# A change to a kernel

A Trainium2 kernel in Tile. Each change is traced through the code before it is run; then its result is given, and at the end why.

## The inputs

From the reference program:

~~~python
D_MODEL = 1024
BATCH = 1
SEQ = 256
DEPTH = 1
CTX_LEN = 256
GRID_W = 64
POOL_WINDOWS = (2, 4, 8, 16)
POOL_GROUPS = len(POOL_WINDOWS)
POOL_GROUP_DIM = 128
POOL_WIDTH = POOL_GROUPS * POOL_GROUP_DIM
GLA_HEADS = 4
GLA_DK = D_MODEL // 2
GLA_DV = D_MODEL
GLA_HK = GLA_DK // GLA_HEADS
GLA_HV = GLA_DV // GLA_HEADS
GLA_GATE_RANK = 16
GLA_GATE_NORMALIZER = 16.0
GLA_CHUNK = 64
N_BRANCHES = 2
IN_WIDTHS = (POOL_WIDTH, GLA_DK, GLA_DK, GLA_DV, GLA_DV, N_BRANCHES * D_MODEL, 2 * GLA_GATE_RANK)
IN_SPLITS = tuple(int(s) for s in np.cumsum(IN_WIDTHS)[:-1])
D_IN = int(sum(IN_WIDTHS))
N_GROUPS = 4
EXPERTS_PER_GROUP = 8
N_EXPERTS = N_GROUPS * EXPERTS_PER_GROUP
TOP_K_IN_GROUP = 2
D_EXPERT = D_MODEL // 2
MOD_CHUNKS = 6
EPS = 1e-6
DEPTH_2 = 2
HEAD_DIM = 64
N_MIXERS = 2
MOBA_HEADS = 16
MOBA_BLOCK = 256
MOBA_TOPK = 3
MOBA_Q_CHUNK = 32
DIL_GROUPS = ((128, 1), (512, 4), (2048, 16))
DIL_HEADS_PER_GROUP = 4
DIL_HEADS = DIL_HEADS_PER_GROUP * len(DIL_GROUPS)
def setup_inputs(seed=0):
    out = dict(first_inputs(seed))
    for name, value in second_inputs(seed + 1).items():
        if name != "x":
            out[name + "_2"] = value
    return out
def setup_inputs(seed=0):
    import zlib
    import numpy as np
    out = dict(_drawn_inputs(seed))
    spreads = {}
    factors = {'c_ctx': 3.33,
     'norm1_g': 3.456,
     'gla_a2_f': 3.613,
     'gla_a2_b': 3.747,
     'gla_onorm_g': 6.762,
     'pool_scale': 3.187,
     'router_grp_b': 64.0,
     'router_exp_b': 64.0,
     'norm2_g': 8.0}
    for name, (base, spread) in spreads.items():
        noise = np.random.default_rng([zlib.crc32(name.encode()), seed]).standard_normal(out[name].shape)
        drawn = base * np.exp(spread * noise) if base else spread * noise
        out[name] = jnp.asarray(drawn.astype(out[name].dtype))
    for name, factor in factors.items():
        out[name] = (out[name] * factor).astype(out[name].dtype)
    return out
~~~

## The kernel

This version passes the check below. Parts that the changes do not touch are left out, as marked.

~~~python
import math
import numpy as np
import concourse.bass as bass
import concourse.tile as tile
from concourse import mybir
from concourse.bass import ds
F32 = mybir.dt.float32
F32R = mybir.dt.float32r
I32 = mybir.dt.int32
U8 = mybir.dt.uint8
AF = mybir.ActivationFunctionType
OP = mybir.AluOpType
AX = mybir.AxisListType
P = 128
D = 1024
S = 256
NT = 2
KT = 8
NE = 32
CAP = 64
DE = 512
EPS = 1e-6
LN_EPS = 1e-5
ALPHA2 = (2.0 * 2) ** 0.25
NEG = -1.0e30
POOL_WINDOWS = (2, 4, 8, 16)
DIL_GROUPS = ((128, 1), (512, 4), (2048, 16))
C_ID, C_LT, C_ONE, C_SEL = 0, 1, 2, 3
C_TF, C_TB, C_RF, C_RB, C_XF, C_XB, C_O16, C_POOL = 4, 5, 6, 7, 8, 9, 10, 11
N_KEEP, N_CONST = 4, 15
# ... lines 31 to 33 left out
    same = (s // 64) == (t // 64)
# ... lines 35 to 73 left out
    return dict(cst=z.reshape(P, -1), rope=rope.reshape(P, -1), msk=msk.reshape(P, -1), iota=iota)
def build(tc, I, out, dbg=None):
# ... lines 76 to 78 left out
    def dump(name, ap):
        if name in dbg:
            nc.gpsimd.dma_start(dbg[name], ap)
    with ExitStack() as top:
        consts = top.enter_context(tc.tile_pool(name="consts", bufs=1))
        psum = top.enter_context(tc.tile_pool(name="psum", bufs=4, space=bass.MemoryType.PSUM))
        small = top.enter_context(tc.tile_pool(name="small", bufs=2))
        main = top.enter_context(tc.tile_pool(name="main", bufs=1))
        ring = top.enter_context(tc.tile_pool(name="ring", bufs=3))
        nc.scalar.preload_act_table_set("natural_log_exp_and_others")
        def PS(tag="ps"):
            return psum.tile([P, 512], F32, name=tag, tag=tag)
        def T2():
            return small.tile([P, 512], F32, name="t2", tag="t2", bufs=5)
        rings = [ring]
        rcount = [0]
        def raw_tile():
            pool = rings[rcount[0] % len(rings)]
            rcount[0] += 1
            return pool.tile([P, 4, 512], F32, name="raw", tag="raw")
        def load_w(w2d, n0, n, kt=KT, into=None):
            tiles = []
            for k0 in range(0, kt, 4):
                kk = min(4, kt - k0)
                t = into.pop(0) if into else raw_tile()
                nc.sync.dma_start(t[:, :kk, :n],
                                  w2d[k0 * P:(k0 + kk) * P, n0:n0 + n].rearrange("(j p) f -> p j f", p=P))
                tiles.append((t, kk))
            return tiles
        keep = consts.tile([P, N_KEEP, P], F32, name="keep")
        vec = consts.tile([94, P], F32, name="vec")
        vecT = consts.tile([P, 94], F32, name="vecT")
        ident = keep[:, C_ID]
        cst_in = I['cst'].rearrange("p (a b) -> p a b", b=P)
        x = main.tile([P, NT, D], F32, name="x")
        nc.sync.dma_start(vec, I['vec'])
        nc.sync.dma_start(keep, cst_in[:, :N_KEEP])
        nc.sync.dma_start(x, I['x'][0].rearrange("(m p) d -> p m d", p=P))
        pv = PS()
        nc.tensor.transpose(pv[:, :94], vec, ident[:94, :94])
        nc.vector.tensor_copy(vecT, pv[:, :94])
        V_C, V_N1, V_N2, V_BM, V_PS, V_ON, V_FN = 0, 16, 24, 32, 80, 84, 86
        def sigm(o, src):
            nc.scalar.activation(o, src, AF.Exp, scale=-1.0)
            nc.scalar.activation(o, o, AF.Ln, bias=1.0)
            nc.scalar.activation(o, o, AF.Exp, scale=-1.0)
        epst = consts.tile([P, 2], F32, name="epst")
        nc.vector.memset(epst[:, 0:1], EPS)
        nc.vector.memset(epst[:, 1:2], LN_EPS)
        def rsqrt(z, ms, eps, between=None):
            n = ms.shape[-1]
            y = small.tile([P, n], F32, name="rsy", tag="rsy")
            t = small.tile([P, n], F32, name="rst", tag="rst")
# ... lines 132 to 141 left out
            nc.vector.scalar_tensor_tensor(z, t, 1.5, y, op0=OP.add, op1=OP.mult)
        ad = ExitStack()
        adp = ad.enter_context(tc.tile_pool(name="adp", bufs=1, side="right"))
        cpad = adp.tile([P, KT, 32], F32, name="cpad")
        nc.vector.memset(cpad, 0.0)
        sg = small.tile([P, 16], F32, name="sg")
# ... lines 148 to 151 left out
        selrow = adp.tile([P, P], F32, name="selrow")
        nc.vector.tensor_copy(selrow, keep[:, C_SEL, 0:1].to_broadcast([P, P]))
        w_mod = I['w_mod'][0]
        def adaln_chunk(i, tiles=None):
            pt = PS()
            for h, (t, kk) in enumerate(tiles or load_w(w_mod, i * 512, 512)):
                for j in range(kk):
                    nc.tensor.matmul(pt[32 * j:32 * j + 32], cpad[:, 4 * h + j], t[:, j], start=(h == 0), stop=(h == 1),
                                     tile_position=(0, 32 * j), skip_group_check=True)
            part = T2()
            nc.scalar.activation(part, pt, AF.Copy)
            return part
        modT = consts.tile([P, 4, 8, 2], F32, name="modT")
        def adaln_T(slot, i, tiles=None):
            part = adaln_chunk(i, tiles)
            h = i % 2
            pp = PS()
            for b in range(4):
                nc.tensor.matmul(pp[:, 2 * b:2 * b + 2], part[:, b * P:(b + 1) * P], keep[:, C_SEL, 0:128:64],
                                 start=True, stop=True, skip_group_check=True)
            nc.vector.tensor_tensor(modT[:, slot, 4 * h:4 * h + 4], pp[:, :8].rearrange("p (b t) -> p b t", t=2),
                                    vecT[:, V_BM + 4 * i:V_BM + 4 * i + 4, None].to_broadcast([P, 4, 2]), op=OP.add)
        def adaln_bc(dst, i):
            d = dst[:, (i % 2) * 512:(i % 2) * 512 + 512]
            nc.sync.dma_start(d, I['b_mod'][0][None, i * 512:(i + 1) * 512].to_broadcast([P, 512]))
            part = adaln_chunk(i)
            pp = PS()
            nc.tensor.matmul(pp, selrow, part, start=True, stop=True)
            nc.vector.tensor_tensor(d, pp, d, op=OP.add)
        def sq_sum(acc, src):
            nc.scalar.activation(T2(), src, AF.Square, accum_out=acc)
        def rms(z, sh):
            ms = small.tile([P, 2], F32, name="ms", tag="ms")
            y = small.tile([P, 1], F32, name="rsy", tag="rsy")
            t = small.tile([P, 1], F32, name="rst", tag="rst")
            nc.vector.tensor_scalar(ms[:, 0:1], sh[:, 0:1], EPS * D, None, op0=OP.add)
            nc.vector.tensor_scalar(ms[:, 1:2], ms[:, 0:1], 1.0 / D, None, op0=OP.mult)
            nc.scalar.activation(y, sh[:, 1:2], AF.Ln, scale=1.0 / D, bias=ms[:, 1:2])
            nc.scalar.activation(y, y, AF.Exp, scale=-0.5)
            nc.vector.tensor_scalar(t, sh[:, 1:2], ms[:, 0:1], -0.5 / D, op0=OP.add, op1=OP.mult)
            nc.vector.scalar_tensor_tensor(t, y, y, t, op0=OP.mult, op1=OP.mult)
            nc.vector.scalar_tensor_tensor(z, t, 1.5, y, op0=OP.add, op1=OP.mult)
        def split2(hi, lo, src):
            nc.scalar.activation(hi, src, AF.Copy)
            nc.vector.tensor_tensor(lo, src, hi.bitcast(F32), op=OP.subtract)
        def hi_lo():
            t = split.tile([P, 2, 2, 512], F32R, name="wsp", tag="wsp")
            return t[:, 0], t[:, 1]
        class Chunk:
            def __init__(self, w2d, n0, n=512, kt=KT, into=()):
                self.wp, self.n, self.into = [], n, list(into)
                self.todo = [t[:, j0:min(j0 + 2, kk), :n] for t, kk in load_w(w2d, n0, n, kt) for j0 in range(0, kk, 2)]
            def split(self, count=None):
                for _ in range(len(self.todo) if count is None else count):
                    w = self.todo.pop(0)
                    jj = w.shape[1]
                    hi, lo = (t[:, :jj, :self.n] for t in (self.into.pop(0) if self.into else hi_lo)())
                    split2(hi, lo, w)
                    self.wp += [(hi[:, j], lo[:, j]) for j in range(jj)]
                return self.wp
        def pieces(w2d, n0, n, kt=KT):
            return Chunk(w2d, n0, n, kt).split()
        in_order = lambda: tc.manual_schedule(engines={nc.tensor.engine, nc.scalar.engine, nc.vector.engine})
        def mmB(ps, xh, xl, m, wp, n=512, first=True, last=True, k0=0):
            sl = slice(m * P, (m + 1) * P)
            e = len(wp) - 1
            for k, (hi, lo) in enumerate(wp):
                nc.tensor.matmul(ps[:, :n], xh[:, k0 + k, sl], hi, start=(first and k == 0), stop=False)
                nc.tensor.matmul(ps[:, :n], xh[:, k0 + k, sl], lo, start=False, stop=False)
                nc.tensor.matmul(ps[:, :n], xl[:, k0 + k, sl], hi, start=False, stop=(last and k == e))
        def mmA(ps, xh, xl, wp, n=512, k0=0, kt=None):
            nf = (n + P - 1) // P
            mw_ = min(n, P)
            kt = kt or len(wp)
            for k, (hi, lo) in enumerate(wp, k0):
                for f in range(nf):
                    p = ps[f // 2][:mw_, (f % 2) * S:(f % 2) * S + S]
                    fs = slice(f * P, f * P + mw_)
                    a, z = (k == 0 and f % 2 == 0), k == kt - 1
                    nc.tensor.matmul(p, hi[:, fs], xh[:, k], start=a, stop=False, skip_group_check=True)
                    nc.tensor.matmul(p, hi[:, fs], xl[:, k], start=False, stop=False, skip_group_check=True)
                    nc.tensor.matmul(p, lo[:, fs], xh[:, k], start=False, stop=z, skip_group_check=True)
        def denseB(w2d, n0, n, ms, kt=KT):
            wp = pieces(w2d, n0, n, kt)
            ps = [PS("mm") for _ in ms]
            for p, (xh, xl, m) in zip(ps, ms):
                mmB(p, xh, xl, m, wp, n)
            return ps
        def pairB(wps, ms):
            ps = []
            for xh, xl, m in ms:
                ps.append([PS("mm") for _ in wps])
                for p, wp in zip(ps[-1], wps):
                    mmB(p, xh, xl, m, wp)
            return ps
        def to_T(src, nk, ev):
            for k in range(0, nk, 2):
                pt = PS()
                for kk in range(min(2, nk - k)):
                    for m in range(NT):
                        nc.tensor.transpose(pt[:, kk * S + m * P:kk * S + (m + 1) * P], src(m, k + kk), ident)
                ev(k, min(2, nk - k), pt)
        def ev_scaled(hi, lo, col):
            def ev(k, n, pt):
                for kk in range(n):
                    v = pt[:, kk * S:(kk + 1) * S]
                    nc.scalar.activation(hi[:, k + kk], v, AF.Copy, scale=col(k + kk))
                    nc.vector.scalar_tensor_tensor(lo[:, k + kk], v, col(k + kk), hi[:, k + kk].bitcast(F32),
                                                   op0=OP.mult, op1=OP.subtract)
            return ev
        def ev_plain(hi, lo):
            def ev(k, n, pt):
                split2(hi[:, k:k + n], lo[:, k:k + n], pt[:, :n * S].rearrange("p (k s) -> p k s", s=S))
            return ev
        def affine_split(hi, lo, src, sc, bi, ks=range(KT)):
            for k in ks:
                t = fp.tile([P, S], F32, name="aff", tag="aff", bufs=3)
                nc.vector.tensor_scalar(t, src[:, k], sc[:, k:k + 1], bi[:, k:k + 1], op0=OP.mult, op1=OP.add)
                split2(hi[:, k], lo[:, k], t)
        with ExitStack() as b1:
            rp = b1.enter_context(tc.tile_pool(name="rp", bufs=1, side="right"))
            split = b1.enter_context(tc.tile_pool(name="split", bufs=4, side="right"))
            r2st = ExitStack()
            fa = r2st.enter_context(tc.tile_pool(name="fa", bufs=1))
            g2b = r2st.enter_context(tc.tile_pool(name="g2p", bufs=1)).tile([P, D], F32, name="g2b")
            fst = ExitStack()
            fp = fst.enter_context(tc.tile_pool(name="fp", bufs=1))
            R1h, R1l = (rp.tile([P, KT, S], F32R, name=n) for n in ("R1h", "R1l"))
            R2h, R2l = (rp.tile([P, KT, S], F32R, name=n) for n in ("R2h", "R2l"))
            cst = fp.tile([P, N_CONST - N_KEEP, P], F32, name="cst")
            FA = fa.tile([P, 2048], F32, name="FA")
            XA = [fa.tile([P, D], F32, name=f"XA{i}") for i in range(NT)]
            F = [fp.tile([P, 2048], F32, name=f"F{i}") for i in range(6)]
            gt = [[FA[:, m * D:(m + 1) * D] for m in range(NT)], XA]
            KG = fa.tile([P, D], F32, name="KG")
            QD = fp.tile([P, 2048], F32, name="QD")
            def f3(t, a=NT):
                return t.rearrange("p (a b) -> p a b", a=a)
            a2 = XA[0][0:33].rearrange("p (d f) -> p d f", d=2)
            ctx = f3(F[0])
            xn, xnT, cnT = f3(F[1]), f3(F[2], KT), f3(F[3], KT)
            sc1 = fp.tile([P, 2, KT], F32, name="sc1")
            w_in = I['w_in'][0]
            early = [t.rearrange("p (j f) -> p j f", j=4) for t in (F[4], F[5], QD, FA)]
            wm = {i: load_w(w_mod, i * 512, 512, into=early) for i in (2, 0)}
            pq, pkx = [PS("mm"), PS("mm")], [PS("mm"), PS("mm")]
            def norm_T(src, dst, dT):
                for m in range(NT):
                    sh = small.tile([P, 2], F32, name="ssh", tag="ssh")
                    z = small.tile([P, 1], F32, name="rsz", tag="rsz")
                    for n in range(2):
                        sq_sum(sh[:, n:n + 1], src[:, m, n * 512:(n + 1) * 512])
                    rms(z, sh)
                    nc.vector.tensor_scalar(dst[:, m], src[:, m], z, None, op0=OP.mult)
                def ev(k, n, pt):
                    nc.scalar.activation(dT[:, k:k + n], pt[:, :n * S].rearrange("p (k s) -> p k s", s=S), AF.Copy)
                to_T(lambda m, k: dst[:, m, k * P:(k + 1) * P], KT, ev)
            def modulated(hi, lo, dT, t, h):
                hs = slice(4 * h, 4 * h + 4)
                nc.vector.scalar_tensor_tensor(sc1[:, t, hs], modT[:, 0, hs, t], 1.0, vecT[:, V_N1 + 4 * h:V_N1 + 4 * h + 4],
                                               op0=OP.add, op1=OP.mult)
                affine_split(hi, lo, dT, sc1[:, t], modT[:, 1, :, t], range(4 * h, 4 * h + 4))
            norm_T(x, xn, xnT)
            wlh = fp.tile([P, KT, 32], F32R, name="wlh")
            wll = fp.tile([P, KT, 32], F32R, name="wll")
            wk = []
            for h in range(2):
                adaln_T(0, 2 + h, wm.get(2 + h))
                if h:
                    wk += pieces(w_in[:512], 1024, 512, 4)
                    mmA(pkx, R1h, R1l, wk, kt=KT)
                adaln_T(1, h, wm.get(h))
                modulated(R1h, R1l, xnT, 0, h)
                mmA(pq, R1h, R1l, pieces(w_in[512 * h:512 * h + 512], 512, 512, 4), k0=4 * h, kt=KT)
            wl = T2()[:, :KT * 32].rearrange("p (k f) -> p k f", k=KT)
            nc.sync.dma_start(wl, w_in[:, 5632:5664].rearrange("(k p) f -> p k f", p=P))
            split2(wlh, wll, wl)
            wk += pieces(w_in[512:], 1024, 512, 4)
            mmA(pkx, R1h, R1l, wk[4:], k0=4, kt=KT)
            nc.sync.dma_start(ctx, I['ctx'][0].rearrange("(m p) d -> p m d", p=P))
            nc.sync.dma_start(cst, cst_in[:, N_KEEP:])
            nc.sync.dma_start(a2, I['a2'].rearrange("p (d f) -> p d f", d=2))
            norm_T(ctx, ctx, cnT)
            for h in range(2):
                modulated(R2h, R2l, cnT, 1, h)
            X = [(R1h, R1l, 0), (R1h, R1l, 1)]
            C = [(R2h, R2l, 0), (R2h, R2l, 1)]
            lrT = fp.tile([33, 2, S], F32, name="lrT")
            nc.vector.memset(lrT[32:33], 1.0)
            wlp = [(wlh[:, k], wll[:, k]) for k in range(KT)]
            la = [[None, None] for _ in range(4)]
            LA = [F[0], F[1]]
            def log_rates(t, xh, xl):
                pl = PS()
                mmA([pl], xh, xl, wlp, 32)
                nc.vector.tensor_copy(lrT[:32, t], pl[:32, :S])
                for m in range(NT):
                    for d in range(2):
                        pz = PS()
                        nc.tensor.matmul(pz, lrT[:, t, m * P:(m + 1) * P], a2[:, d], start=True, stop=True)
                        e = T2()
                        i = m * 2 + d
                        dst = LA[t][:, i * 512:(i + 1) * 512]
# ... lines 355 to 363 left out
            dec = fp.tile([P, 2, 4, 4], F32, name="dec")
            kinv = [f3(F[4], 2)[:, d].rearrange("p (h s) -> p h s", h=4) for d in range(2)]
            krx = [[F[5][:, (m * 2 + d) * 512:(m * 2 + d + 1) * 512] for d in range(2)] for m in range(NT)]
            qdec = [f3(QD, 2)[:, d].rearrange("p (h s) -> p h s", h=4) for d in range(2)]
            SS = F[4]
            def Sb(d, h):
                return SS[:, (d * 4 + h) * 256:(d * 4 + h + 1) * 256]
            log_rates(1, R1h, R1l)
            gbc = KG
            adaln_T(2, 8)
            log_rates(0, R2h, R2l)
            for i in range(2):
                nc.scalar.activation(kT[:, 2 * i:2 * i + 2], pkx[i].rearrange("p (h s) -> p h s", h=2), AF.Copy)
            for d in range(2):
                for m in range(NT):
                    pc = PS()
                    for h in range(4):
                        nc.tensor.matmul(pc[:, h * P:(h + 1) * P], la[2 + m][d][:, h * P:(h + 1) * P],
                                         cst[:, -N_KEEP + C_TF + d], start=True, stop=True, skip_group_check=True)
                    ms = slice(m * P, (m + 1) * P)
                    en = T2()
                    nc.scalar.activation(ecum[d][:, :, ms], pc.rearrange("p (h s) -> p h s", h=4), AF.Exp)
                    nc.scalar.activation(en, pc, AF.Exp, scale=-1.0)
                    nc.vector.tensor_tensor(kinv[d][:, :, ms], en.rearrange("p (h s) -> p h s", h=4), kT[:, :, ms], op=OP.mult)
                nc.vector.tensor_copy(dec[:, d], ecum[d][:, :, 63::64] if d == 0 else ecum[d][:, :, 0::64])
                for i in range(2):
                    nc.vector.scalar_tensor_tensor(qdec[d][:, 2 * i:2 * i + 2], pq[i].rearrange("p (h s) -> p h s", h=2),
                                                   128 ** -0.5, ecum[d][:, 2 * i:2 * i + 2], op0=OP.mult, op1=OP.mult)
            for m in range(NT):
# ... lines 393 to 395 left out
                for d in range(2):
                    pr = PS()
                    nc.tensor.matmul(pr, cst[:, -N_KEEP + C_RF + d], la[2 + m][d], start=True, stop=True)
                    e = T2()
                    nc.scalar.activation(e, pr, AF.Exp)
                    nc.vector.tensor_tensor(krx[m][d], e, pkt, op=OP.mult)
# ... lines 402 to 416 left out
            mk = fp.tile([P, 2, P], U8, name="mk")
# ... lines 418 to 438 left out
            oss = fp.tile([P, 2, NT, 2], F32, name="oss")
            ors = fp.tile([P, 2, NT, 2], F32, name="ors")
            og = f3(F[2])
            for hp in range(2):
# ... lines 443 to 452 left out
                for m in range(NT):
                    po.append(PS("mm"))
                    for hh in range(2):
                        h = 2 * hp + hh
# ... lines 457 to 478 left out
                for m in range(NT):
                    for hh in range(2):
                        junk = fp.tile([P, 256], F32, name="aff", tag="aff", bufs=3)
# ... lines 482 to 485 left out
                for m in range(NT):
                    for hh in range(2):
                        h = 2 * hp + hh
                        nc.vector.tensor_scalar(og[:, m, h * 256:(h + 1) * 256], po[m][:, hh * 256:(hh + 1) * 256],
                                                ors[:, hp, m, hh:hh + 1], None, op0=OP.mult)
            gg = f3(QD)
            for h in range(2):
                pg = denseB(w_in, 2560 + h * 512, 512, X)
                for m in range(NT):
                    sgm = T2()
                    hs = slice(h * 512, (h + 1) * 512)
                    sigm(sgm, pg[m])
                    nc.vector.tensor_tensor(sgm, sgm, pg[m], op=OP.mult)
                    nc.gpsimd.tensor_tensor(og[:, m, hs], og[:, m, hs], sgm, op=OP.mult)
                adaln_bc(gbc, 4 + h)
                adaln_bc(g2b, 10 + h)
            u = f3(F[0])[:, :, :512]
            pu = denseB(w_in, 0, 512, X)
            for m in range(NT):
                nc.scalar.activation(u[:, m], pu[m], AF.Copy)
            plT = F[5][:, :1024].rearrange("p (g s) -> p g s", g=4)
            pw = fp.tile([P, 4, P], F32, name="pw")
            nc.sync.dma_start(pw, I['pool_w'][0].rearrange("g c e -> c g e"))
            yph, ypl = R2h[:, 0:4], R2l[:, 0:4]
            for g in range(4):
                pp = PS()
                for m in range(NT):
                    nc.tensor.matmul(pp[:, m * P:(m + 1) * P], u[:, m, g * P:(g + 1) * P], cst[:, -N_KEEP + C_POOL + g],
                                     start=True, stop=True, skip_group_check=True)
                nc.scalar.activation(plT[:, g], pp[:, :S], AF.Copy)
                py = PS()
                nc.tensor.matmul(py[:, :S], pw[:, g], plT[:, g], start=True, stop=True)
                ev_scaled(yph, ypl, lambda k: vecT[:, V_PS + k:V_PS + k + 1])(g, 1, py)
            for i in range(4):
                pg = denseB(w_in, 3584 + i * 512, 512, X)
                for m in range(NT):
                    sigm(gt[i // 2][m][:, (i % 2) * 512:(i % 2 + 1) * 512], pg[m])
            to_T(lambda m, k: og[:, m, k * P:(k + 1) * P], KT,
                 ev_scaled(R1h, R1l, lambda k: vecT[:, V_ON + k % 2:V_ON + k % 2 + 1]))
            for h in range(2):
                py = denseB(I['w_pool_br'][0], h * 512, 512, [(yph, ypl, 0), (yph, ypl, 1)], kt=4)
                for m in range(NT):
                    dst = gt[0][m][:, h * 512:(h + 1) * 512]
                    nc.vector.tensor_tensor(dst, py[m], dst, op=OP.mult)
            fst.close()
            rtp = r2st.enter_context(tc.tile_pool(name="rtp", bufs=1))
            ring2 = r2st.enter_context(tc.tile_pool(name="ring2", bufs=6))
            lo2 = b1.enter_context(tc.tile_pool(name="lo2", bufs=4))
            rings[:] = [ring2] * 6 + [ring] * 3
            rcount[0] = 0
            rw = rtp.tile([P, KT, 36], F32, name="rw")
            rb = rtp.tile([1, 36], F32, name="rb")
            iota = rtp.tile([P, 64], F32, name="iota")
            nc.gpsimd.dma_start(rw, I['rw'].rearrange("(k p) g -> p k g", p=P))
            nc.gpsimd.dma_start(rb, I['rb'])
            nc.gpsimd.dma_start(iota, I['iota'])
            sc2 = rtp.tile([P, KT], F32, name="sc2")
            sh2 = rtp.tile([P, KT], F32, name="sh2")
            nc.vector.scalar_tensor_tensor(sc2, modT[:, 2, :, 0], 1.0, vecT[:, V_N2:V_N2 + 8], op0=OP.add, op1=OP.mult)
            nc.vector.tensor_copy(sh2, modT[:, 3, :, 0])
            rws = rtp.tile([P, KT, 36], F32, name="rws")
            nc.vector.tensor_tensor(rws, rw, sc2[:, :, None].to_broadcast([P, KT, 36]), op=OP.mult)
            pb = PS()
            for k in range(KT):
                nc.tensor.matmul(pb[:36, 0:1], rw[:, k], sh2[:, k:k + 1], start=(k == 0), stop=(k == KT - 1))
            lbb = T2()[:36, :P]
            nc.vector.tensor_copy(lbb, pb[:36, 0:1].to_broadcast([36, P]))
            pb = PS()
            nc.tensor.matmul(pb[:, :36], lbb, ident[:36, :36], start=True, stop=False)
            nc.tensor.matmul(pb[:, :36], keep[0:1, C_ONE], rb, start=False, stop=True)
            lbias = rtp.tile([P, 36], F32, name="lbias")
            nc.vector.tensor_copy(lbias, pb[:, :36])
            w32 = rtp.tile([P, 32], F32, name="w32")
            w64 = rtp.tile([P, 32], F32, name="w64")
            nc.vector.tensor_scalar(w32, iota[:, 0:32], -1.0, 33.0, op0=OP.mult, op1=OP.add)
            nc.vector.tensor_scalar(w64, w32, 32.0, None, op0=OP.add)
            rt = lambda name, *shape: rtp.tile([P, NT] + list(shape), F32, name=name)
            A, rk, cmb, cmo = rt("A", NE), rt("rk", NE), rt("cmb", NE), rt("cmo", NE)
            L, Lm, s8, gm, rs2 = rt("rL", 36), rt("rLm", NE), rt("s8", 8), rt("gm", 1), rt("rs2", 1)
            def gated(h, m, py):
                a, b = (gt[i][m][:, h * 512:(h + 1) * 512] for i in range(2))
                nc.vector.tensor_tensor(b, py, b, op=OP.mult)
                nc.vector.tensor_tensor(a, a, b, op=OP.add)
            def mix_T(m, h):
                pt = PS()
                for k in range(4):
                    nc.tensor.transpose(pt[:, k * P:(k + 1) * P], gt[0][m][:, h * 512 + k * P:h * 512 + (k + 1) * P], ident)
                ks, ts = slice(4 * h, 4 * h + 4), slice(m * P, (m + 1) * P)
                split2(R2h[:, ks, ts], R2l[:, ks, ts], pt.rearrange("p (k s) -> p k s", k=4))
            xT = [t.rearrange("p (k s) -> p k s", k=KT) for t in XA]
            ssx = [rtp.tile([P, 4], F32, name=f"ssx{m}") for m in range(NT)]
            pl = {}
            def add_x(m, c0, n, py):
                cs = slice(c0, c0 + n)
                t = T2()[:, :n]
                nc.vector.tensor_tensor(t, py, gbc[:, cs], op=OP.mult)
                nc.vector.tensor_tensor(x[:, m, cs], x[:, m, cs], t, op=OP.add)
            def sq_x(m, c0, n, acc):
                nc.scalar.activation(T2()[:, :n], x[:, m, c0:c0 + n], AF.Square, accum_out=ssx[m][:, acc:acc + 1])
            def x_T(m, c0, n, act=False):
                pt, k0, kk = PS(), c0 // P, n // P
                for k in range(kk):
                    nc.tensor.transpose(pt[:, k * P:(k + 1) * P], x[:, m, c0 + k * P:c0 + (k + 1) * P], ident)
                pt = pt[:, :n].rearrange("p (k s) -> p k s", k=kk)
                if act:
                    nc.scalar.activation(xT[m][:, k0:k0 + kk], pt, AF.Copy)
                    return
                nc.vector.tensor_copy(xT[m][:, k0:k0 + kk // 2], pt[:, :kk // 2])
                nc.scalar.activation(xT[m][:, k0 + kk // 2:k0 + kk], pt[:, kk // 2:], AF.Copy)
            def logits(m, k0, n):
                if k0 == 0:
                    pl[m] = PS()
                for k in range(k0, k0 + n):
                    nc.tensor.matmul(pl[m][:, :36], xT[m][:, k], rws[:, k], start=(k == 0), stop=(k == KT - 1))
            def route(m, z):
                v = lambda n, w: small.tile([P, w], F32, name=n, tag=n, bufs=1)
# ... lines 602 to 616 left out
            def slots(m):
                pR = PS()
                for j in range(m + 1):
                    nc.tensor.matmul(pR[:, :NE], keep[:, C_LT if j == m else C_ONE], A[:, j], start=(j == 0), stop=(j == m))
                nc.vector.scalar_tensor_tensor(rk[:, m], pR[:, :NE], 1.0, A[:, m], op0=OP.add, op1=OP.mult)
            def route_weights():
                ex = small.tile([P, NT, 38], F32, name="rex", tag="rex", bufs=1)
                sg = small.tile([P, NT, 1], F32, name="rsg", tag="rsg", bufs=1)
# ... lines 625 to 636 left out
            wo = [Chunk(I['w_o'][0], 0),
                  Chunk(I['w_o'][0], 512, into=[lambda: (his.pop(0), lo2.tile([P, 2, 512], F32R, name="lo2", tag="lo2"))] * 4)]
# ... lines 639 to 678 left out
            def quarter(q, h):
                qs = slice(q * 256, q * 256 + 256)
                mmB(po[1][1 + q], R2h, R2l, 1, [(a[:, qs], b[:, qs]) for a, b in wo[1].wp[4 * h:4 * h + 4]], 256,
                    first=(h == 0), last=(h == 1), k0=4 * h)
# ... lines 683 to 724 left out
            def second_half():
                route(1, rs2[:, 1])
                slots(1)
# ... lines 728 to 731 left out
        with ExitStack() as mo:
            mwk = mo.enter_context(tc.tile_pool(name="mwk", bufs=2, side="right"))
            ring3 = r2st.enter_context(tc.tile_pool(name="ring3", bufs=8))
# ... lines 735 to 737 left out
            over = mwk.tile([P, NT, NE], F32, name="over", bufs=1)
            nov = small.tile([P, 1], F32, name="nov", bufs=1)
# ... lines 740 to 744 left out
            flag = mwk.tile([1, 1], I32, name="flag", bufs=1)
# ... lines 746 to 748 left out
            def silu_mul(hid, p1, p3):
                nc.scalar.activation(hid, p1, AF.Silu)
                nc.vector.tensor_tensor(hid, hid, p3, op=OP.mult)
            def add_moe(m, ns, src, scale):
                t = T2()
                nc.vector.scalar_tensor_tensor(t, src, scale, g2b[:, ns], op0=OP.mult, op1=OP.mult)
                nc.vector.tensor_tensor(x[:, m, ns], x[:, m, ns], t, op=OP.add)
            def expert_weights(p):
                es = (2 * p, 2 * p + 1)
                return ([load_w(w1[e], 0, 512) for e in es], [load_w(w3[e], 0, 512) for e in es],
                        [[load_w(w2[e], n * 512, 512, 4)[0][0] for e in es] for n in range(2)])
            def pair(p, last=None):
                W1, W3, W2 = last or expert_weights(p)
                wo = mwk.tile([P, NT, 2, CAP], F32, name="wo", tag="wo")
# ... lines 763 to 772 left out
                hid = mwk.tile([P, 512], F32, name="hid", tag="hid")
# ... lines 774 to 778 left out
                woT = mwk.tile([P, NT, P], F32, name="woT", tag="woT")
# ... lines 780 to 783 left out
                hT = mwk.tile([P, 4, P], F32, name="hT", tag="hT")
                nc.scalar.activation(hT, pT.rearrange("p (j s) -> p j s", j=4), AF.Copy)
                y = []
                def out_half(n):
                    ns = slice(n * 512, (n + 1) * 512)
                    py = PS("mm")
                    for j in range(4):
                        for i in range(2):
                            nc.tensor.matmul(py[64 * i:64 * i + 64], hT[:, j, 64 * i:64 * i + 64], W2[n][i][:, j],
                                             start=(j == 0), stop=(j == 3), tile_position=(0, 64 * i), skip_group_check=True)
                    y.append(mwk.tile([P, 512], F32, name="y", tag="y"))
                    nc.vector.tensor_tensor(y[n], py, g2b[:, ns], op=OP.mult)
                def scatter(m, n):
                    ns = slice(n * 512, (n + 1) * 512)
                    pa = PS()
                    nc.tensor.matmul(pa, woT[:, m], y[n], start=True, stop=True)
                    nc.vector.tensor_tensor(x[:, m, ns], pa, x[:, m, ns], op=OP.add)
# ... lines 801 to 806 left out
            def overflow():
                rv = nc.values_load(flag[0:1, 0:1])
                with tc.If(rv > 0):
# ... lines 810 to 817 left out
                    with tc.For_i(0, NE, 1) as e:
                        hs = []
                        for w in (w1, w3):
                            pp = [PS("mm") for _ in range(NT)]
                            for k in range(KT):
                                wt = mwk.tile([P, 512], F32, name="y", tag="y")
# ... lines 824 to 828 left out
                        for m in range(NT):
                            hid = mwk.tile([P, 512], F32, name="hid", tag="hid")
# ... lines 831 to 834 left out
                            t = mwk.tile([P, 4, P], F32, name="hT", tag="hT")
                            nc.scalar.activation(t, pT.rearrange("p (j s) -> p j s", j=4), AF.Copy)
                            hTs.append(t)
                        for n in range(2):
                            ns = slice(n * 512, (n + 1) * 512)
                            pp = [PS("mm") for _ in range(NT)]
                            for j in range(4):
                                wt = mwk.tile([P, 512], F32, name="y", tag="y")
# ... lines 843 to 847 left out
                        sh = mwk.tile([P, NT, NE], F32, name="over", bufs=1)
# ... lines 849 to 864 left out
            def f_T(m, n):
                pt = PS()
                for k in range(4):
                    nc.tensor.transpose(pt[:, k * P:(k + 1) * P], x[:, m, (4 * n + k) * P:(4 * n + k + 1) * P], ident)
                t = T2().rearrange("p (k s) -> p k s", k=4)
                nc.vector.tensor_tensor(t, pt.rearrange("p (k s) -> p k s", k=4),
                                        vecT[:, V_FN + 4 * n:V_FN + 4 * n + 4, None].to_broadcast([P, 4, P]), op=OP.mult)
                return t
# ... lines 873 to 880 left out
        with ExitStack() as b2:
            bp = b2.enter_context(tc.tile_pool(name="bp", bufs=1, side="right"))
            lnames = ('ln_mix_g_2', 'ln_mix_b_2', 'ln_mlp_g_2', 'ln_mlp_b_2')
            def rowbc(ap1d, nm):
                t = bp.tile([P, D], F32, name=nm, tag=nm, bufs=1)
                nc.gpsimd.dma_start(t, ap1d[None].to_broadcast([P, D]))
                return t
            fb = rowbc(I['final_norm_g'], "bb")
            rope = bp.tile([P, NT, 2, 64], F32, name="rope")
            msk = bp.tile([P, 7, P], F32, name="msk")
            nc.gpsimd.dma_start(rope, I['rope'].rearrange("p (m a b) -> p m a b", m=NT, a=2))
            nc.gpsimd.dma_start(msk, I['msk'].rearrange("p (a b) -> p a b", a=7))
            split = b2.enter_context(tc.tile_pool(name="split2", bufs=8, side="right"))
            rp = b2.enter_context(tc.tile_pool(name="rp2", bufs=1, side="right"))
            x4 = b2.enter_context(tc.tile_pool(name="x4", bufs=4, side="right"))
            rpo = b2.enter_context(tc.tile_pool(name="rpo", bufs=1, side="right"))
            hTh, hTl = (rp.tile([P, KT, S], F32R, name=n) for n in ("hTh", "hTl"))
            oTh, oTl = (rpo.tile([P, KT, S], F32R, name=n) for n in ("oTh", "oTl"))
            h = x
            H = [(hTh, hTl, 0), (hTh, hTl, 1)]
            O = [(oTh, oTl, 0), (oTh, oTl, 1)]
            def h_split(m, n, src):
                ks, ts = slice(4 * n, 4 * n + 4), slice(m * P, (m + 1) * P)
                split2(hTh[:, ks, ts], hTl[:, ks, ts], src)
            def h_T(m, n):
                pt = PS()
                for k in range(4):
                    nc.tensor.transpose(pt[:, k * P:(k + 1) * P], h[:, m, (4 * n + k) * P:(4 * n + k + 1) * P], ident)
                h_split(m, n, pt.rearrange("p (k s) -> p k s", k=4))
            def x4_pair():
                return tuple(x4.tile([P, 2, 512], F32R, name="x4", tag="x4") for _ in range(2))
            def chunks(w2d, cs, into=()):
                return lambda: [Chunk(w2d, c * 512, into=into if c == cs[0] else ()) for c in cs]
            rsf = bp.tile([P, NT, 1], F32, name="rsf")
            ps0 = [[PS("mm") for _ in range(2)] for _ in range(NT)]
            def first_prod(m, c, h):
                mmB(ps0[m][c], hTh, hTl, m, (c0, c1)[c].wp[4 * h:4 * h + 4], first=(h == 0), last=(h == 1), k0=4 * h)
# ... lines 918 to 935 left out
            for m in range(NT):
                sh = small.tile([P, 2], F32, name="ssh", tag="ssh")
# ... lines 938 to 947 left out
            def ln_sum(m, n, ps, st):
                ns = slice(n * 512, (n + 1) * 512)
                nc.vector.scalar_tensor_tensor(h[:, m, ns], h[:, m, ns], ALPHA2, ps, op0=OP.mult, op1=OP.add)
                nc.vector.bn_stats(st[:, n], h[:, m, ns])
            def ln_apply(m, st, gb, bb, last=False):
                mv = small.tile([P, 2], F32, name="mv", tag="mv")
                z = small.tile([P, 1], F32, name="rsz", tag="rsz")
                nc.vector.bn_aggr(mv, st)
                hs = [h[:, m, n * 512:(n + 1) * 512] for n in range(2)]
                rsqrt(z, mv[:, 1:2], 1, lambda: [
                    nc.vector.scalar_tensor_tensor(hs[n], hs[n], mv[:, 0:1], gb[:, n * 512:(n + 1) * 512], op0=OP.subtract, op1=OP.mult)
                    for n in range(2)])
                for n in range(2):
                    nc.vector.scalar_tensor_tensor(hs[n], hs[n], z, bb[:, n * 512:(n + 1) * 512], op0=OP.mult, op1=OP.add)
                    if last:
                        nc.sync.dma_start(out[0][m * P:(m + 1) * P, n * 512:(n + 1) * 512], hs[n])
            def boundary(first, rest, gb, bb, c0, c1):
                st = [small.tile([P, 2, 6], F32, name="st", tag="st") for _ in range(NT)]
# ... lines 966 to 991 left out
            def ln_vectors(names, layer):
                return [rowbc(I[n][layer], t) for n, t in zip(names, ("gb", "bb"))]
            def attention(layer, nh, w_qkv, w_o, dil, ps, nxt):
# ... lines 995 to 997 left out
                v = ap_.tile([P, NT, width], F32, name="v")
                mx = ap_.tile([P, NT, nh], F32, name="mx")
                sm = ap_.tile([P, NT, nh], F32, name="sm")
                sc = ap_.tile([P, NT, nh], F32, name="sc")
                pr = {}
                qcol, kcol = {}, {}
                def rotate(c, pq):
                    qk = x4.tile([P, NT, 512], F32, name="x4", tag="x4")
                    qT = x4.tile([P, 4, S], F32, name="x4", tag="x4")
# ... lines 1007 to 1016 left out
                    def ev(k, n, pt):
                        nc.scalar.activation(qT[:, k:k + n], pt[:, :n * S].rearrange("p (k s) -> p k s", s=S), AF.Copy,
                                             scale=(0.125 if c * 4 + k < nf else 1.0))
                        for i in range(n):
                            f = c * 4 + k + i
                            (qcol if f < nf else kcol)[f % nf] = qT[:, k + i]
                    to_T(lambda m, k: qk[:, m, k * P:(k + 1) * P], 4, ev)
                def v_chunk(n0, n):
                    pvv = denseB(w_qkv, 2 * width + n0, n, H)
                    for m in range(NT):
                        nc.scalar.activation(v[:, m, n0:n0 + n], pvv[m][:, :n], AF.Copy, scale=rs[m])
                def scores(h0):
                    for m in range(NT):
# ... lines 1030 to 1037 left out
                        for b in range(2):
                            t = ap_.tile([P, 2 * w], F32, name=f"pr{m}", tag=f"pr{m}", bufs=4)
# ... lines 1040 to 1058 left out
                def p_T(h0):
                    for hd in range(h0, h0 + 4):
                        pt = PS()
                        nc.tensor.transpose(pt[:, 0:P], pr[0, hd], ident)
                        nc.tensor.transpose(pt[:, P:2 * P], pr[1, hd][:, 0:P], ident)
                        nc.tensor.transpose(pt[:, 2 * P:3 * P], pr[1, hd][:, P:2 * P], ident)
                        pTs[hd] = ap_.tile([P, 3 * P], F32, name="pT", tag="pT", bufs=8)
                        if hd % 2:
                            nc.vector.tensor_copy(pTs[hd], pt[:, :3 * P])
                        else:
                            nc.scalar.activation(pTs[hd], pt[:, :3 * P], AF.Copy)
                def p_v(h0):
                    po = PS("mm")
                    for i in range(4):
                        vs = slice((h0 + i) * 64, (h0 + i + 1) * 64)
                        for j, (m, kt) in enumerate(((0, 0), (1, 0), (1, 1))):
                            nc.tensor.matmul(po[:, m * S + i * 64:m * S + (i + 1) * 64], pTs[h0 + i][:, j * P:(j + 1) * P], v[:, kt, vs],
                                             start=(i == 0 and j == 0), stop=(kt == m), skip_group_check=True)
                    return po
                def o_mul(h0, po):
                    o = ap_.tile([P, NT, S], F32, name="o", tag="o", bufs=2)
                    nc.vector.tensor_tensor(o.rearrange("p m (h d) -> p m h d", d=64), po.rearrange("p (m h d) -> p m h d", m=NT, d=64),
                                            sc[:, :, h0:h0 + 4, None].to_broadcast([P, NT, 4, 64]), op=OP.mult)
                    return o
                def o_T(h0, o):
                    to_T(lambda m, k: o[:, m, k * P:(k + 1) * P], 2, ev_plain(oTh[:, h0 // 2:h0 // 2 + 2], oTl[:, h0 // 2:h0 // 2 + 2]))
                def finish(py, wo, gb, bb, c0, c1):
                    def first():
                        for n in range(2):
                            mmB(py[n], oTh, oTl, 0, wo[n].wp[4:], first=False, k0=4)
                        return py[:2]
                    def rest0():
                        mmB(py[2], oTh, oTl, 1, wo[0].wp[4:], first=False, k0=4)
                        py.append(PS("mm"))
                        return py[2:]
                    e = nf - (1 if dil else 2)
                    return boundary(first, [rest0, lambda: mmB(py[3], oTh, oTl, 1, wo[1].wp[:e], last=False),
                                            lambda: mmB(py[3], oTh, oTl, 1, wo[1].wp[e:], first=False, k0=e)], gb, bb, c0, c1)
# ... lines 1097 to 1134 left out
                else:
# ... lines 1136 to 1148 left out
                    lse = ap_.tile([P, NT, 3, 4], F32, name="lse3")
                    lm = ap_.tile([P, NT, 4], F32, name="lm")
# ... lines 1151 to 1186 left out
            def mlp(layer, ph, nxt):
                wi, wo_ = I['mlp_w_in_2'][layer], I['mlp_w_out_2'][layer]
                gb, bb = ln_vectors(lnames[2:4], layer)
                def hid_tiles():
                    return [mp.tile([P, 4, S], F32R, name=n, tag=n, bufs=2) for n in ("hh", "hl")]
                def sq_relu(src):
                    r = mp.tile([P, 512], F32, name="rl", tag="rl", bufs=2)
                    q = mp.tile([P, 512], F32, name="sq", tag="sq", bufs=2)
                    nc.scalar.activation(r, src, AF.Relu)
                    nc.vector.tensor_tensor(q, r, r, op=OP.mult)
                    return q
                def hidden(c):
                    return hidden_of(pieces(wi, c * 512, 512))
                def hidden_of(wp):
                    ph = [PS(), PS()]
                    mmA(ph, hTh, hTl, wp)
                    hh, hl = hid_tiles()
                    for i in range(2):
                        split2(hh[:, 2 * i:2 * i + 2].rearrange("p a b -> p (a b)"),
                               hl[:, 2 * i:2 * i + 2].rearrange("p a b -> p (a b)"), sq_relu(ph[i]))
                    return hh, hl
# ... lines 1208 to 1217 left out
                def out_pieces(c):
                    return [pieces(wo_[c * 512:(c + 1) * 512], n * 512, 512, 4) for n in range(2)]
# ... lines 1220 to 1231 left out
                def out_half(m, n, cs=(0, 1)):
                    for i in cs:
                        mmB(acc[m][n], hid[i][0], hid[i][1], m, wps[i][n].wp, first=False, last=(i == 1))
                def first():
                    for i in range(2):
                        for n in range(2):
                            out_half(0, n, (i,))
                    return acc[0]
                def rest0():
                    out_half(1, 0)
                    return acc[1]
                with in_order():
# ... lines 1244 to 1249 left out
                    st = [small.tile([P, 2, 6], F32, name="st", tag="st") for _ in range(NT)]
# ... lines 1251 to 1260 left out
            with tc.tile_pool(name="ap1", bufs=1, side="right") as ap_:
                ps = attention(0, 16, qkv_a, I['moba_w_o_2'][0], False, ps, chunks(wi[0], (0, 1), [x4_pair] * 2))
            dump("h1", h)
            with tc.tile_pool(name="mp1", bufs=1, side="right") as mp:
                ps = mlp(0, ps, chunks(qkv_b, (0, 1)))
            dump("h2", h)
            with tc.tile_pool(name="ap2", bufs=1, side="right") as ap_:
                ps = attention(1, 12, qkv_b, I['dil_w_o_2'][0], True, ps, chunks(wi[1], (0, 1), [x4_pair] * 2))
            dump("h3", h)
            with tc.tile_pool(name="mp2", bufs=1, side="right") as mp:
                mlp(1, ps, None)
_INS = ['x', 'ctx', 'w_mod', 'b_mod', 'w_in', 'pool_w', 'w_pool_br', 'w_gla_br', 'w_o', 'moe_w1', 'moe_w3', 'moe_w2',
# ... lines 1273 to 1280 left out
    a2 = np.zeros((33, 2, 512), np.float32)
    a2[0:16, 0], a2[16:32, 1] = g['gla_a2_f'][0], g['gla_a2_b'][0]
    a2[32, 0], a2[32, 1] = g['gla_ab_f'][0], g['gla_ab_b'][0]
# ... lines 1284 to 1287 left out
def kernel(**inputs):
    import concourse.bacc as bacc
    from concourse.bass_utils import run_bass_kernel_spmd
    nc = bacc.Bacc("TRN2", target_bir_lowering=False, num_devices=1)
    arrays = {f"in_{n}_dram": a for n, a in _layout(inputs).items()}
    I = {n[3:-5]: nc.dram_tensor(n, a.shape, mybir.dt.from_np(a.dtype), kind="ExternalInput").ap()
         for n, a in arrays.items()}
    out = nc.dram_tensor("out_0_dram", (1, S, D), F32, kind="ExternalOutput").ap()
    with tile.TileContext(nc, schedule_with_timeline_sim=True) as tc:
        build(tc, I, out)
    r = run_bass_kernel_spmd(nc, [arrays], core_ids=[0])
    return r.results[0]["out_0_dram"]
~~~

## The check

Each version is built for the chip and then run in the instruction-level simulator with its race detector on. The run must end, and the outputs must be finite and agree with the reference within bounds. A version can fail by a data race, a semaphore race, a deadlock, NaN or inf, wrong values, a read of memory that it has not written, or a refusal by the build. The simulator fills memory that was never written with NaN and refuses most reads of bytes that still belong to an earlier tile. Tile gives a tile its slot at its first write; tiles of one tag take their slots in the order in which the code first writes them, while other ready work may be reordered; a deadlock over slots is found when the kernel is built.

## Change 1, to the kernel above

~~~diff
--- before.py
+++ after.py
@@ -292,8 +292,22 @@
             xn, xnT, cnT = f3(F[1]), f3(F[2], KT), f3(F[3], KT)
             sc1 = fp.tile([P, 2, KT], F32, name="sc1")
             w_in = I['w_in'][0]
-            early = [t.rearrange("p (j f) -> p j f", j=4) for t in (F[4], F[5], QD, FA)]
-            wm = {i: load_w(w_mod, i * 512, 512, into=early) for i in (2, 0)}
+            wl = T2()[:, :KT * 32].rearrange("p (k f) -> p k f", k=KT)
+            rt2 = [t[:, k:k + 4].rearrange("p (a c) s -> p a (c s)", a=2) for t in (R2h, R2l) for k in (0, 4)]
+            r2 = [lambda: (rt2[0], rt2[2]), lambda: (rt2[1], rt2[3])]
+            with tc.manual_schedule(engines={nc.sync.engine}):
+                early = [t.rearrange("p (j f) -> p j f", j=4) for t in (F[4], F[5], QD, FA, F[3], F[0])]
+                wm = {i: load_w(w_mod, i * 512, 512, into=early) for i in (2, 0)}
+                wq = [Chunk(w_in[:512], 512, 512, 4, r2)]
+                wm[3] = load_w(w_mod, 3 * 512, 512, into=early)
+                wkc = [Chunk(w_in[:512], 1024, 512, 4)]
+                wm[1] = load_w(w_mod, 512, 512)
+                wq.append(Chunk(w_in[512:], 512, 512, 4, r2))
+                wkc.append(Chunk(w_in[512:], 1024, 512, 4))
+                nc.sync.dma_start(wl, w_in[:, 5632:5664].rearrange("(k p) f -> p k f", p=P))
+                nc.sync.dma_start(ctx, I['ctx'][0].rearrange("(m p) d -> p m d", p=P))
+                nc.sync.dma_start(cst, cst_in[:, N_KEEP:])
+                nc.sync.dma_start(a2, I['a2'].rearrange("p (d f) -> p d f", d=2))
             pq, pkx = [PS("mm"), PS("mm")], [PS("mm"), PS("mm")]
             def norm_T(src, dst, dT):
                 for m in range(NT):
@@ -316,21 +330,16 @@
             wll = fp.tile([P, KT, 32], F32R, name="wll")
             wk = []
             for h in range(2):
-                adaln_T(0, 2 + h, wm.get(2 + h))
+                adaln_T(0, 2 + h, wm[2 + h])
                 if h:
-                    wk += pieces(w_in[:512], 1024, 512, 4)
+                    wk += wkc[0].split()
                     mmA(pkx, R1h, R1l, wk, kt=KT)
-                adaln_T(1, h, wm.get(h))
+                adaln_T(1, h, wm[h])
                 modulated(R1h, R1l, xnT, 0, h)
-                mmA(pq, R1h, R1l, pieces(w_in[512 * h:512 * h + 512], 512, 512, 4), k0=4 * h, kt=KT)
-            wl = T2()[:, :KT * 32].rearrange("p (k f) -> p k f", k=KT)
-            nc.sync.dma_start(wl, w_in[:, 5632:5664].rearrange("(k p) f -> p k f", p=P))
+                mmA(pq, R1h, R1l, wq[h].split(), k0=4 * h, kt=KT)
+            wk += wkc[1].split()
+            mmA(pkx, R1h, R1l, wk[4:], k0=4, kt=KT)
             split2(wlh, wll, wl)
-            wk += pieces(w_in[512:], 1024, 512, 4)
-            mmA(pkx, R1h, R1l, wk[4:], k0=4, kt=KT)
-            nc.sync.dma_start(ctx, I['ctx'][0].rearrange("(m p) d -> p m d", p=P))
-            nc.sync.dma_start(cst, cst_in[:, N_KEEP:])
-            nc.sync.dma_start(a2, I['a2'].rearrange("p (d f) -> p d f", d=2))
             norm_T(ctx, ctx, cnT)
             for h in range(2):
                 modulated(R2h, R2l, cnT, 1, h)
~~~

### Trace

1. The diff, in order.
   - Hunk 1a: `wl = T2()...` moves from after the h loop to before the loads (tag `t2`, 5 buffers).
   - Hunk 1b: `rt2` makes four [P, 2, 512] views of R2h and R2l; `r2` holds two lambdas giving (hi, lo) pairs.
   - Hunk 1c: under `tc.manual_schedule(engines={nc.sync.engine})`, `early` gains F[3] and F[0]. The loads are wm 2, wm 0, wq[0], wm 3, wkc[0], wm 1, wq[1], wkc[1], then the DMAs into `wl`, `ctx`, `cst` and `a2`. Tag `raw` has 3 buffers.
   - Hunk 2: the loop uses the preloaded chunks; `split2(wlh, wll, wl)` follows the last `mmA(pkx...)`; the old DMAs go.

2. `early` count. Each kt=8 load pops two tiles: wm 2 takes F[4], F[5]; wm 0 takes QD, FA; wm 3 takes F[3], F[0]. wm 1 is called without `into`. Is a list passed empty or overdrawn? `into.pop(0) if into` pops exactly six of six. That closes.

3. Bytes under F[3] and F[0]. F[3] is `cnT`, first written by `norm_T(ctx, ctx, cnT)` after the loop. F[0] is `ctx`, now written by the DMA inside the block. wm 3 in F[0] is read by `adaln_T(0, 3, wm[3])`, coded after the ctx DMA. Does the ctx DMA overwrite wm 3 before that read? In trace order the DMA write of `ctx` comes before the matmul reads of F[0], through the same tile. The order in the source is: load wm 3 into F[0] (block), DMA `ctx` into F[0] (block), then `adaln_T(0, 3, wm[3])`.

4. That is followed exactly. `wm[3] = load_w(w_mod, 3 * 512, 512, into=early)` pops F[3] first (k0=0), then F[0] (k0=4). `ctx = f3(F[0])` is the same tile, 2048 columns. `nc.sync.dma_start(ctx, I['ctx'][0]...)` is traced next, still before the h loop. Tile takes dependencies from program order: the ctx DMA is a write after write on F[0], and `adaln_chunk(3)` then reads `t[:, j]` for h=1 after that write. So its matmuls with `cpad[:, 4 + j]` multiply ctx rows, not rows 512 to 1023 of w_mod. Before the change, ctx was loaded after the loop, and F[0] held no weights. The dependency makes this ordered, so no race: the read simply gets ctx.

5. What that value does. `adaln_T(0, 3, ...)` fills `modT[:, 0, 4:8]`, the scale of the upper half of the model dimension. It feeds `sc1` in `modulated` for both x and ctx, hence R1 and R2, q, k and everything after. The contents are finite, and half of the contraction of that chunk would be wrong by the size of the inputs. This holds on every schedule that runs to the end.

6. The other weight buffers against later DMAs in the block. `cst` is its own tile. `a2` is `XA[0][0:33]`, not in `early`. `wl` is a T2 tile. Only F[0] collides.

7. The `raw` ring: 3 slots. First writes in order: wq[0], wkc[0], wm 1 first half, wm 1 second half, wq[1], wkc[1]. The fourth, fifth and sixth need a release each. wq[0] and wkc[0] are released by their splits, which need only their DMAs and destinations (R2 views, `wsp` tiles). The sixth needs a third release: wm 1's first half, read by `adaln_T(1, 1, wm[1])`, or wq[1], whose split rewrites R2 and so follows `mmA(pq...)` at h=0. Both lie well into the loop.

8. Does the loop progress without the later sync DMAs? The order held on sync puts the `wl` DMA after wkc[1]. `wl` is a `t2` tile whose first write is coded before every T2 of `norm_T(x, xn, xnT)`: `nc.scalar.activation(T2(), src, AF.Square, accum_out=acc)`. Tiles of one tag are first written in code order, so the first Square follows the `wl` DMA.

9. The chain, followed round. The `wl` DMA follows wkc[1]'s DMA by the manual order. wkc[1] needs a third `raw` release. wq[1]'s split needs the h=0 `mmA(pq)`, which reads R1, written by `modulated` from xnT, which needs the Squares. wm 1's halves are read by `adaln_T(1, 1)` into a PS tile, which in tag `ps` follows the transposes of `norm_T`; those read `dst`, scaled by `z`, again from the Squares. The Squares need T2 tiles after `wl`. The cycle closes.

10. A second, independent link: the ctx DMA is ahead of `adaln_T(0, 3)` by the dependency of step 4 and behind wkc[1] on sync. `adaln_T(0, 3)`'s matmuls therefore wait for wkc[1]; its `pt` is a `ps` tile coded before that of `adaln_T(1, 1)`, which must release wm 1 for wkc[1]. So even without the T2 link, `adaln_T(1, 1)`'s `pt` stands behind `adaln_T(0, 3)`'s, and wq[1]'s split does give another way out: it needs only `mmA(pq)` at h=0, which uses `modT` half 0 and `adaln_T(1, 0)`. But that release must come from wq[1] loaded, which it is after two releases, so this link alone leaves a way through, if the engines' order lets that split go first.

11. R2 as scratch: `rt2[0]`, `rt2[2]` cover R2h[0:4], R2l[0:4]; 4 × 256 = 2 × 512 columns. wq[1] rewrites the same bytes after the h=0 matmuls, and `modulated(R2h, ...)` after the h=1 ones; each is a tracked write after read. `Chunk` copies the list, so both get two entries. The operands stay F32R. No fault here.

12. Weighing. Two faults stand: the cycle over `t2` and `raw` slots with the sync order, found while the kernel is built, and the ctx load into F[0] before wm 3 is read, which would give wrong values in `modT`. The first is met at the build, before any value is computed. The forecast is a deadlock; wrong values follow if the scheduler lets later T2 tiles go ahead of `wl`.

Verdict before the run: it deadlocks (chance of passing: 3 in 100).

### Result

The version deadlocked.

~~~text
DeadlockException: Deadlock detected!
Tile raw_149 (needed by I-150, InstDMACopy from kernel.py::104) is waiting for a slot of tag 'raw' (without tag= or offset=, a tile's tag is its name) of pool 'ring' (bufs=3); all of that tag's slots are held by raw_143, raw_145, raw_147.
If the tiles on a line above must be live at the same time, raise bufs= for their tag or give some of them another tag.
  line 1305, in kernel: with tile.TileContext(nc, schedule_with_timeline_sim=True) as tc:
~~~

## Trying a fix

Step 9 names the cycle: raw_149 is wkc[1]'s tile, and raw_143, raw_145 and raw_147 are wm 1's halves and wq[1]. The repair must take `wl` off tag `t2` and, for step 4, load `ctx` after wm 3 is read. `KG` is idle then.

~~~diff
--- before.py
+++ after.py
@@ -293,5 +293,5 @@
             sc1 = fp.tile([P, 2, KT], F32, name="sc1")
             w_in = I['w_in'][0]
-            wl = T2()[:, :KT * 32].rearrange("p (k f) -> p k f", k=KT)
+            wl = KG[:, :KT * 32].rearrange("p (k f) -> p k f", k=KT)
             rt2 = [t[:, k:k + 4].rearrange("p (a c) s -> p a (c s)", a=2) for t in (R2h, R2l) for k in (0, 4)]
             r2 = [lambda: (rt2[0], rt2[2]), lambda: (rt2[1], rt2[3])]
@@ -306,5 +306,4 @@
                 wkc.append(Chunk(w_in[512:], 1024, 512, 4))
                 nc.sync.dma_start(wl, w_in[:, 5632:5664].rearrange("(k p) f -> p k f", p=P))
-                nc.sync.dma_start(ctx, I['ctx'][0].rearrange("(m p) d -> p m d", p=P))
                 nc.sync.dma_start(cst, cst_in[:, N_KEEP:])
                 nc.sync.dma_start(a2, I['a2'].rearrange("p (d f) -> p d f", d=2))
@@ -333,4 +332,5 @@
                 adaln_T(0, 2 + h, wm[2 + h])
                 if h:
+                    nc.sync.dma_start(ctx, I['ctx'][0].rearrange("(m p) d -> p m d", p=P))
                     wk += wkc[0].split()
                     mmA(pkx, R1h, R1l, wk, kt=KT)
~~~

The Squares no longer follow the `wl` DMA, so the loop can reach `adaln_T(1, 1)` and release wm 1's slots for wkc[1]. The ctx write now follows the reads of wm 3 in F[0]. No space is added: `KG` is rewritten only after `split2(wlh, wll, wl)` in the printed code. The remaining risk is the held sync order meeting other waits, or a use of the scratch views in R2 that the build refuses. Chance of passing: 86 in 100.

The patched version passed the check.

The run confirms that the build passes with `wl` in `KG` and the `ctx` load after wm 3's read; the two repairs were not tried apart, and the patched version was not run on a chip. The patch cures the fault, giving up only `ctx`'s early place in the held order. "The repair must take `wl` off tag `t2`" is too strong: loading `wl` after the loop, as before the change, would also break the cycle. "Must" is too strong for `ctx` as well: with wm 3's second half in a buffer other than F[0], the early `ctx` load would overwrite no weights.

## Why change 1 failed

The deadlock rests on the check's rule that tiles of one tag are first written in code order. Free slots do not help: though `t2` has 5 buffers, a later tile of the tag still follows its first write, here a DMA held far back on sync. Before the change the `wl` tile and its DMA stood after the loop, so the Squares of `norm_T(x, xn, xnT)` came first, and `ctx` was loaded into F[0] when no weights were there. For F[0] the rule is program order: a read traced after a write gets that write's data, so an early `ctx` load replaces half of wm 3.

On a chip. The build stops while the instructions are being ordered, so no program exists and nothing reaches a chip.

The trace in hindsight. Steps 7 to 9 decided it. The message reports the `raw` end of their cycle and names neither `wl` nor `t2`; those links follow from the code and the check's rule.

Step 10 is false in "`adaln_T(0, 3)`'s matmuls therefore wait for wkc[1]": of the eight matmuls of its `adaln_chunk` only the last four read F[0]; the first four read F[3], whose load stands ahead of `wkc[1]`. The step itself found that this link alone leaves a way through, so the forecast did not rest on it.

The second fault, `ctx` loaded into F[0] before `adaln_T(0, 3, wm[3])` reads it, follows from the code, but no run showed its wrong values. The patched version does not have it: its `ctx` DMA comes after that call.

To carry over. When loads are hoisted into a manually ordered queue, list the first writes of every slot tag they touch: a DMA late in that order which is the first write of a tile of a shared tag holds back the first writes of all later tiles of that tag, and the build deadlocks where a load ahead of that DMA waits for a release that needs one of them. Check as well that no hoisted load writes a buffer whose present contents are still to be read.
